# A change to a kernel

A Trainium2 kernel in raw Bass. Each change is traced through the code before it is run; then its result is given, and at the end why.

## The inputs

From the reference program:

~~~python
D_MODEL = 1024
BATCH = 1
SEQ = 256
DEPTH = 2
D_FF = 2816
DN_HEADS = 4
DN_HEAD_DIM = 128
DN_KEY_DIM = DN_HEADS * DN_HEAD_DIM
DN_VAL_DIM = DN_HEADS * DN_HEAD_DIM
DN_CONV = 4
DN_CHUNK = 64
CV_CHANNELS = 512
CV_KERNEL = 31
MLA_HEADS = 4
MLA_Q_LORA = 384
MLA_KV_LORA = 256
MLA_NOPE = 128
MLA_ROPE = 64
MLA_V = 128
ATTN_BLOCK = 128
ROPE_THETA = 10000.0
N_BRANCHES = 3
DEEPNORM_ALPHA = (2 * DEPTH) ** 0.25
DEEPNORM_BETA = (8 * DEPTH) ** -0.25
NORM_EPS = 1e-5
IN_SIZES = (DN_KEY_DIM, DN_KEY_DIM, DN_VAL_DIM, DN_VAL_DIM, DN_HEADS, DN_HEADS,
            2 * CV_CHANNELS, MLA_Q_LORA, MLA_KV_LORA, MLA_ROPE, N_BRANCHES * D_MODEL)
D_IN = sum(IN_SIZES)
N_MIXERS = 2
CONV_WIDTH = 3
ATTN_GROUPS = ((128, 1), (512, 4), (2048, 16))
N_GROUPS = len(ATTN_GROUPS)
HEADS_PER_GROUP = 5
HEAD_DIM = 64
ATTN_WIDTH = N_GROUPS * HEADS_PER_GROUP * HEAD_DIM
N_EXPERTS = 8
TOP_K = 2
D_FF_EXPERT = 2816
RMS_EPS = 1e-6
N_EVEN = (DEPTH + 1) // 2
N_ODD = DEPTH // 2
def setup_inputs(seed=0):
    out = dict(first_inputs(seed))
    for name, value in second_inputs(seed + 1).items():
        if name != "x":
            out[name + "_2"] = value
    return out
def setup_inputs(seed=0):
    import zlib
    import numpy as np
    out = dict(_drawn_inputs(seed))
    spreads = {}
    factors = {'b_gate': 8.0,
     'dn_a_log': 2.888,
     'dn_norm_w': 18.223,
     'cv_glu_b': 7.794,
     'cv_dw_b': 6.033,
     'cv_ln_g': 8.0,
     'cv_ln_b': 8.0,
     'cv_b_pw2': 4.579,
     'mla_q_norm_w': 8.0,
     'mla_kv_norm_w': 8.0}
    for name, (base, spread) in spreads.items():
        noise = np.random.default_rng([zlib.crc32(name.encode()), seed]).standard_normal(out[name].shape)
        drawn = base * np.exp(spread * noise) if base else spread * noise
        out[name] = jnp.asarray(drawn.astype(out[name].dtype))
    for name, factor in factors.items():
        out[name] = (out[name] * factor).astype(out[name].dtype)
    return out
~~~

## The kernel

This version passes the check below. Parts that the changes do not touch are left out, as marked.

~~~python
from contextlib import ExitStack
import numpy as np
import concourse.bass as bass
from concourse import mybir
F32 = mybir.dt.float32
F32R = mybir.dt.float32r
I32 = mybir.dt.int32
ALU = mybir.AluOpType
ACT = mybir.ActivationFunctionType
AX = mybir.AxisListType
P = 128
SEQ, D, DEPTH = 256, 1024, 2
TT = SEQ // P
KD = D // P
# ... lines 15 to 29 left out
PANEL = 512
GATE_PANELS = 3 * D // PANEL
AH, AD, AG, AJ = 15, 64, 3, 5
AW = AH * AD
# ... lines 34 to 49 left out
PI_SAFE = 3.1415925
MIXER_PANELS = (
    [("qkv", [("w_in", 0, D, PANEL * i, PANEL)]) for i in range(3)]
    + [("glu", [("w_in", 0, D, C_GLU + PANEL * i, PANEL)]) for i in range(2)]
    + [("z", [("w_in", 0, D, C_Z, 520)]),
       ("lora", [("w_in", 0, D, C_CQ, PANEL)]),
       ("lora", [("w_in", 0, D, C_CQ + PANEL, C_GATE - C_CQ - PANEL)])]
    + [("gate", [("w_in", 0, D, C_GATE + PANEL * i, PANEL)]) for i in range(GATE_PANELS)]
    + [("cv_out", [("cv_w_pw2", 0, CV, 0, D)]),
       ("dn_out", [("dn_w_o", 0, HEADS * HD, 0, D)]),
       ("mla_up", [("mla_w_uq", 0, QL, 0, HEADS * (NOPE + ROPE)), ("mla_w_ukv", 0, KVL, 0, HEADS * (NOPE + VD))]),
       ("mla_out", [("mla_w_o", 0, HEADS * VD, 0, D)]),
       ("out", [("w_out", 0, D // 2, 0, D)]),
       ("out", [("w_out", D // 2, D // 2, 0, D)])])
SECOND_PANELS = (
    [("conv_in", [("conv_w_in_2", 0, D, PANEL * i, PANEL)]) for i in range(6)]
    + [("conv_out", [("conv_w_out_2", 0, D // 2, 0, D)]), ("conv_out", [("conv_w_out_2", D // 2, D // 2, 0, D)])]
    + [("qk", [("attn_w_qkv_2", 0, D, PANEL * i, min(PANEL, 2 * AW - PANEL * i))]) for i in range(4)]
    + [("v", [("attn_w_qkv_2", 0, D, 2 * AW + 480 * i, 480)]) for i in range(2)]
    + [("attn_out", [("attn_w_o_2", 0, PANEL, 0, D)]),
       ("attn_out", [("attn_w_o_2", PANEL, 384, 0, D), ("attn_w_o_2", 896, 64, 0, D)])])
assert len(MIXER_PANELS) == MIX_USES
COLUMN_USES, ROW_USES = (1, 2, 3, 4, 8, 9, 10, 11, 12, 13), (5, 6)
SPLIT_USES = sorted(COLUMN_USES + ROW_USES)
# ... lines 74 to 86 stand in the diff
    return DEPTH * SECOND_LAYER + 16 * sum(u <= use and u % 2 == use % 2 for u in SECOND_SPLIT)
GATHERED, X_READY = second_half_landed(18), second_half_landed(19)
E_WIDTH, E_STEPS = 512, 6
E_LOADS = 3 * E_STEPS
E_START = (512, 0, 1024, 1536, 2048, 2560)
E_WORDS = KD * E_WIDTH
E_AT = (2 * DEPTH + 1) * NS
E_BASE = E_AT + 1
E_TURNED = 4 * (DEPTH * 3 + 4)
E_ORDER = ["g1", "u1", "d0", "g2", "u2", "d1", "g3", "u3", "d2", "g4", "u4", "d3", "g5", "u5", "d4", "g0", "d5", "u0"]
E_SLOT = dict(g1=0, u1=1, d0=2, g2=3, u2=0, d1=1, g3=2, u3=3, d2=0, g4=1, u4=2, d3=3, g5=0, u5=4, d4=1, d5=5, g0=2, u0=3)
E_AFTER = dict(g1="u5", u1="d4", d0="g0", g2="u0", u2="g1", d1="u1", g3="d0", u3="g2", d2="u2", g4="d1", u4="g3", d3="u3",
               g5="d2", u5="d2", d4="g4", d5="d5", g0="u4", u0="d3")
E_NARROW = ("g5", "u5", "d5")
def expert_cols(s):
    return min(E_WIDTH, FF - s * E_WIDTH)
def load_number(name):
    return 3 + E_ORDER.index(name)
def slot_loads(name):
    own = [m for m in E_ORDER if E_SLOT[m] == E_SLOT[name]]
    return len(own), own.index(name)
PANEL_WORDS = max(sum(-(-rows // P) * cols for _, rows, cols in [(m, r, c) for m, _, r, _, c in pieces])
                  for _, pieces in MIXER_PANELS + SECOND_PANELS)
def landed(use):
    return 16 * sum(len(MIXER_PANELS[u][1]) for u in range(use % 2, use + 1, 2))
LANDED_LAYER = [landed(MIX_USES - 2), landed(MIX_USES - 1)]
def landed_second(use):
    return DEPTH * LANDED_LAYER[use % 2] + 16 * sum(len(SECOND_PANELS[u][1]) for u in range(use % 2, use + 1, 2))
E_IN = [16 * E_AT] * 3 + [16 * 2 * DEPTH * MOD_UNITS] + [landed_second(len(SECOND_PANELS) - 2), landed_second(len(SECOND_PANELS) - 1)]
assert len(SECOND_PANELS) % 2 == 0
def build(nc, a, out):
    with ExitStack() as ctx:
# ... lines 119 to 122 left out
        def v3(tile, at, *dims):
            n = int(np.prod(dims))
            piece = tile[:, at:at + n]
            if len(dims) == 1:
                return piece
            names = "abcd"[:len(dims)]
            return piece.rearrange(f"p ({' '.join(names)}) -> p {' '.join(names)}", **dict(zip(names, dims)))
# ... lines 130 to 141 left out
        HT = sb("HT", [P, KD, SEQ])
# ... lines 143 to 177 left out
        banks = ctx.enter_context(nc.psum_tensor("banks", [P, 8, 512], F32))
# ... lines 179 to 187 left out
        def expert_shape(name):
            cols = expert_cols(int(name[1]))
            return (cols // P, D) if name[0] == "d" else (KD, cols)
# ... lines 191 to 255 left out
        conv_x, attn_x = parts(12288, 2048, KD, SEQ), parts(13824, 2048, KD, SEQ)
        a_v = v3(arena, 0, TT, AW)
        a_qk = v3(arena, 2048, TT, 2 * AW)
        a_rot = v3(arena, 5888, TT, 2 * AW)
# ... lines 260 to 263 left out
        a_o = v3(arena, 19584, TT, AW)
        a_oT = v3(arena, 9728, KD, SEQ)
        a_t = v3(mod_sum, 0, 2, AW)
        a_t2 = v3(mod_unit, 0, 2, AW)
# ... lines 268 to 314 left out
        panel_used = sem("panel_used")
# ... lines 316 to 319 left out
        pair_done, pair_taken = sem("pair_done"), sem("pair_taken")
# ... lines 321 to 354 left out
        slots_taken, scattered, sum_done = sem("slots_taken"), sem("scattered"), sem("sum_done")
        half_high, half_low, half_used, mix_low = weigh_turned, weigh_taken, slots_taken, weigh_ready
# ... lines 357 to 361 left out
        def expert_done(i, name, before=False):
            return i * E_LOADS + load_number(name) + 1 - (E_LOADS if before else 0)
        def expert_half(i, name, h, before=False):
            return E_BASE + expert_done(i, name, before) * 2 - 1 + h
        def mix_half(q):
            use, h = SPLIT_USES[q // 2], q % 2
            if use in ROW_USES:
                cols = 520 if use == 5 else PANEL
                return [v3(t[use % 2], 0, KD, cols)[:, 4 * h:4 * h + 4, 0:512] for t in (panel, panel_rest)] + [v3(mix_high, q % 3 * 2048, 4, 512)]
            return [v3(t[use % 2], 0, KD, PANEL)[:, :, h * SEQ:(h + 1) * SEQ] for t in (panel, panel_rest)] + [v3(mix_high, q % 3 * 2048, KD, SEQ)]
        def second_part(use, h):
            name, (piece,) = SECOND_PANELS[use]
            cols = piece[4]
            q = 2 * SECOND_SPLIT.index(use) + h
            if name == "conv_in":
                return [v3(t[use % 2], 0, KD, cols)[:, :, h * SEQ:(h + 1) * SEQ] for t in (panel, panel_rest)] + [v3(mix_high, q % 3 * 2048, KD, SEQ)]
            return [v3(t[use % 2], 0, KD, cols)[:, 4 * h:4 * h + 4, :] for t in (panel, panel_rest)] + [v3(mix_high, q % 3 * 2048, 4, cols)]
        def second_high_count(use, h):
            return HIGHS + stage_of(use) + 2 * SECOND_SPLIT.index(use) + h + 1
        def second_low_count(use, h):
            return LOWS + 2 * SECOND_SPLIT.index(use) + h + 1
# ... lines 383 to 387 left out
        def _(sp):
# ... lines 389 to 429 left out
            def panel_load(pieces, use, parity, l=None):
                sp.wait_ge(panel_used, use + 1)
                at = 0
                for name, r0, nr, c0, cols in pieces:
                    k = -(-nr // P)
                    src = a[name][bass.ds(l, 1), r0:r0 + nr, c0:c0 + cols] if l is not None else a[name][0:1, r0:r0 + nr, c0:c0 + cols]
                    if nr % P:
                        dst = panel[parity][0:nr, at:at + cols]
                        src = src.rearrange("o p n -> p (o n)")
                    else:
                        dst = v3(panel[parity], at, k, cols)
                        src = src.rearrange("o (k p) n -> p (o k) n", p=P)
                    sp.dma_start(dst, src).then_inc(panel_in[parity], 16)
                    at += k * cols
            def split_load(pieces, use, l):
                name, r0, nr, c0, cols = pieces[0]
                src = a[name][bass.ds(l, 1), r0:r0 + nr, c0:c0 + cols].rearrange("o (k p) n -> p (o k) n", p=P)
                dst = v3(panel[use % 2], 0, KD, cols)
                for h, landed_half in enumerate((panel_in, panel_in_second)):
                    if use in COLUMN_USES and use - 2 in COLUMN_USES:
                        sp.wait_ge(pair_done, l * 22 + (2 * (use - 2) + h + 1 if use < 8 else 2 * (use - 2) + h - 5))
                    else:
                        sp.wait_ge(panel_used, l * MIX_USES + use + 1)
                    part_of = (lambda t: t[:, 4 * h:4 * h + 4, :]) if use in ROW_USES else (lambda t: t[:, :, h * SEQ:(h + 1) * SEQ])
                    sp.dma_start(part_of(dst), part_of(src)).then_inc(landed_half[use % 2], 16)
            def second_split_load(piece, use):
                name, r0, nr, c0, cols = piece
                src = a[name][0:1, r0:r0 + nr, c0:c0 + cols].rearrange("o (k p) n -> p (o k) n", p=P)
                dst = second_part(use, 0)[0], second_part(use, 1)[0]
                for h, landed_half in enumerate((panel_in, panel_in_second)):
                    if use - 2 not in SECOND_SPLIT:
                        sp.wait_ge(panel_used, DEPTH * MIX_USES + use + 1)
                    elif use < 8:
                        sp.wait_ge(pair_done, DEPTH * 22 + 2 * (use - 2) + h + 1)
                    else:
                        sp.wait_ge(half_used, HALVES_USED + 2 * (use - 11) + h + 1)
                    part_of = src[:, :, h * SEQ:(h + 1) * SEQ] if use < 8 else src[:, 4 * h:4 * h + 4, :]
                    sp.dma_start(dst[h], part_of).then_inc(landed_half[use % 2], 16)
            def norm_loads(which, l):
                sp.dma_start(row_g[:], row(a[which + "_g"][bass.ds(l, 1), :])).then_inc(norm_in, 16)
                sp.dma_start(row_b[:], row(a[which + "_b"][bass.ds(l, 1), :])).then_inc(norm_in, 16)
            def param_loads(l):
                def to(at, n, name, pat, **kw):
                    sp.dma_start(rows[at:at + n, 0, :], a[name][bass.ds(l, 1)].rearrange(pat, **kw)).then_inc(param_in, 16)
                to(ROW_GATE, 24, "b_gate", "o (b p) -> (o b) p", p=P)
                to(ROW_CONV, 48, "dn_conv_w", "o j (b p) -> (o j b) p", p=P)
                to(ROW_GLU, 8, "cv_glu_b", "o (b p) -> (o b) p", p=P)
                to(ROW_DWB, 4, "cv_dw_b", "o (b p) -> (o b) p", p=P)
                to(ROW_LNG, 4, "cv_ln_g", "o (b p) -> (o b) p", p=P)
                to(ROW_LNB, 4, "cv_ln_b", "o (b p) -> (o b) p", p=P)
                to(ROW_PW, 8, "cv_b_pw2", "o (b p) -> (o b) p", p=P)
                to(ROW_QN, QB, "mla_q_norm_w", "o (b p) -> (o b) p", p=P)
                to(ROW_KVN, KVB, "mla_kv_norm_w", "o (b p) -> (o b) p", p=P)
                sp.dma_start(rows[0:TAPS * CB, 1, :],
                             a["cv_dw_w"][bass.ds(l, 1)].rearrange("o j (b p) -> (o j b) p", p=P)).then_inc(param_in, 16)
                sp.dma_start(norm_row[:], row(a["dn_norm_w"][bass.ds(l, 1), :])).then_inc(param_in, 16)
                sp.dma_start(head_rows[:, 0:HEADS], row(a["dn_a_log"][bass.ds(l, 1), :])).then_inc(param_in, 16)
                sp.dma_start(head_rows[:, HEADS:], row(a["dn_dt_bias"][bass.ds(l, 1), :])).then_inc(param_in, 16)
            sp.dma_start(H[:], a["x"][0].rearrange("(t p) d -> p t d", p=P)).then_inc(setup_in, 16)
            sp.dma_start(rows[0:96, 0, :], a["mod_b_2"].rearrange("i j (b p) -> (i j b) p", p=P)).then_inc(setup_row, 16)
            sp.dma_start(rows[96:128, 0, :], a["norm_g_2"].rearrange("i j (b p) -> (i j b) p", p=P)).then_inc(setup_row, 16)
            sp.dma_start(rows[0:8, 1, :], a["c_2"].rearrange("o (b p) -> (o b) p", p=P)).then_inc(setup_row, 16)
            sp.dma_start(rows[8:32, 1, :], a["conv_w_2"][0].rearrange("j (b p) -> (j b) p", p=P)).then_inc(setup_row, 16)
# ... lines 493 to 496 left out
            with sp.Fori(0, DEPTH) as l:
# ... lines 498 to 511 left out
                sp.wait_ge(pair_done, l * 22 + 22)
                ffn_loads(of_layer("ffn2_w_gate", l), of_layer("ffn2_w_up", l), of_layer("ffn2_w_down", l), n + NS,
                          (mod[:, 1].rearrange("o (k p) n -> p (o k) n", p=P), l * 2 + 1), lambda: norm_loads("ln3", l))
            for use, (name, pieces) in enumerate(SECOND_PANELS):
                if use in SECOND_SPLIT:
# ... lines 517 to 521 left out
            first = [a[name][0, 0:1].rearrange("o (k p) n -> p (o k) n", p=P) for name in ("moe_w_gate_2", "moe_w_up_2")]
            c = slice(E_START[0], E_START[0] + E_WIDTH)
            sp.wait_ge(panel_used, 2 + DEPTH * MIX_USES + len(SECOND_PANELS))
            for h, landed_half in enumerate((expert_in, expert_in_second)):
                sp.dma_start(half_of(expert_tile("g0"), h), half_of(first[0], h)[:, :, c]).then_inc(landed_half[E_SLOT["g0"]], 16)
            sp.wait_ge(grow_done, 4)
            for h, landed_half in enumerate((expert_in, expert_in_second)):
                sp.dma_start(half_of(expert_tile("u0"), h), half_of(first[1], h)[:, :, c]).then_inc(landed_half[E_SLOT["u0"]], 16)
# ... lines 530 to 618 left out
        mm = nc.tensor.matmul
# ... lines 620 to 622 left out
        def split_mm(out, w, x, start, stop):
            mm(out, w[0], x[0], start=start, stop=False)
            mm(out, w[0], x[1], start=False, stop=False)
            return mm(out, w[1], x[0], start=False, stop=stop)
        def ffn_in(bank, weights):
            for f in range(FB):
                for k in range(KD):
                    last = split_mm(banks[:, bank, f * SEQ:(f + 1) * SEQ], [w[:, k, f * P:(f + 1) * P] for w in weights],
# ... lines 631 to 640 left out
        def down_block(units, weights, f, t, start, stop):
            for c in range(2):
                last = split_mm(banks[:, 2 * t + c, :], [u[:, f, t * P:(t + 1) * P] for u in units],
                                [w[:, f, c * 512:(c + 1) * 512] for w in weights], start, stop)
            return last
        def ffn_down_last(pe, n):
            for t in range(TT):
                for s, units, weights in ((NS - 2, unit_parts, down_parts), (NS - 1, last_unit_parts, last_down_parts)):
# ... lines 649 to 651 left out
                    for f in range(FB):
                        last = down_block(units, weights, f, t, False, s == NS - 1 and f == FB - 1)
                    if t == TT - 1:
                        last.then_inc(down_done, 1)
                    elif s == NS - 1:
                        last.then_inc(tile_done, 1)
        def ffn_down(pe, n, s, first=False, final=False, units=unit_parts, weights=down_parts, width=SEQ):
            pe.wait_ge(down_low, n + s + 2)
            pe.wait_ge(act_ready, n + s + 1)
            for f in range(FB):
                for t in range(width // P):
                    last = down_block(units, weights, f, t, first and f == 0, final and f == FB - 1)
            last.then_inc(down_done, 1)
        def ffn_pe(pe, n, f):
# ... lines 666 to 670 left out
            ffn_down(pe, n, 0, first=True)
# ... lines 672 to 685 left out
        def expert_in_pe(pe, i, name, bank, skipped=0):
            w = expert_parts(name)
            cols = expert_cols(int(name[1]))
            for h in range(2):
                pe.wait_ge(expert_lo, expert_half(i, name, h))
                for k in range(KD // 2 * h, KD // 2 * (h + 1)):
                    last = split_mm(banks[:, bank, 0:cols], [v[:, k, :] for v in slot_x_parts], [v[:, k, :] for v in w], k == 0, k == KD - 1)
# ... lines 693 to 704 left out
        def expert_down_pe(pe, i, s, step, skipped=0):
# ... lines 706 to 708 left out
            def block(f, c):
                return split_mm(banks[:, c, :], [u[:, f, :] for u in slot_unit_parts], [v[:, f, c * 512:(c + 1) * 512] for v in w],
# ... lines 711 to 726 left out
        def expert_pe(pe, i, final=False):
# ... lines 728 to 751 left out
            pe.wait_ge(slots_taken, SLOTS_TAKEN + i + 1)
# ... lines 753 to 778 left out
        def panel_high(act, n, s, landed_, done, tile, weights, high):
            act.wait_ge(landed_, (n + s) * 16 + 16)
            act.wait_ge(done, n + s + 1)
            for half in halves(tile):
                act_fn(weights[0][:, half, :], tile[:, half, :], ACT.Copy).then_inc(high, 1)
# ... lines 784 to 799 left out
        def x_high_act(act, x=x_parts, width=SEQ):
            for half in halves(HT):
                act_fn(x[0][:, half, :], HT[:, half, 0:width], ACT.Copy).then_inc(x_high, 1)
# ... lines 803 to 841 left out
        def expert_act(act, i, weigh_act, gathered_act, slots_act, last=False):
# ... lines 843 to 876 left out
        def ht_act(act, before, t):
            for half in range(2):
                act.wait_ge(turned, before + 2 * t + half + 1)
                act_fn(HT[:, 4 * half:4 * half + 4, t * P:(t + 1) * P],
# ... lines 881 to 886 left out
        def mod_vec(dve, m, j, cols):
            dve.wait_ge(mod_in, (m * MOD_UNITS + j) * 16 + 16)
            ts(mod_sum[:, cols], mod_w[:, 0, :], misc_col[:, 0:1], None, ALU.mult)
            for k in range(1, KD):
                dve.drain()
                stt(mod_sum[:, cols], mod_w[:, k, :], misc_col[:, k:k + 1], mod_sum[:, cols], ALU.mult, ALU.add)
            dve.drain().then_inc(mod_used, 1)
        def panel_low(dve, n, s, high, tile, weights, low):
            for i, half in enumerate(halves(tile)):
                dve.wait_ge(high, (n + s) * 2 + i + 1)
                last = tt(weights[1][:, half, :], tile[:, half, :], weights[0][:, half, :].bitcast(F32), ALU.subtract)
# ... lines 898 to 904 left out
        def x_low_vec(dve, f, x=x_parts, width=SEQ):
            for i, half in enumerate(halves(HT)):
                dve.wait_ge(x_high, f * 2 + i + 1)
                tt(x[1][:, half, :], HT[:, half, 0:width], x[0][:, half, :].bitcast(F32), ALU.subtract).then_inc(x_low, 1)
# ... lines 909 to 917 left out
        def ffn_vec(dve, n, m=None):
            def step(s, final=False):
# ... lines 920 to 923 left out
                elif m is not None:
# ... lines 925 to 956 left out
        def expert_vec(dve, i, last=False):
# ... lines 958 to 998 left out
        def mixer_pe(pe, l):
            def panel_ready(use):
                pe.wait_ge(panel_in[use % 2], l * LANDED_LAYER[use % 2] + landed(use))
                return panel[use % 2]
            def pair_bank(i):
                if i >= 4:
                    pe.wait_ge(pair_taken, l * 23 + i - 3)
                return banks[:, 4 + i % 4, :]
            def half_ready(q):
                pe.wait_ge(half_low, l * MIX_HALVES + q + 1)
                return mix_half(q)[:0:-1]
            def projection(use, first_pair):
                for j in range(2):
                    weights = half_ready(2 * SPLIT_USES.index(use) + j)
                    bank = pair_bank(first_pair + j)
                    for half in range(2):
                        for k in range(KD):
                            last = split_mm(bank[:, half * SEQ:(half + 1) * SEQ], [w[:, k, half * P:(half + 1) * P] for w in weights],
                                            [v[:, k, :] for v in x_parts], k == 0, k == KD - 1)
                    last.then_inc(pair_done, 1)
                    if j == 1:
                        pe.drain().then_inc(panel_used, 1)
# ... lines 1021 to 1027 left out
            def project_tile(tile, j, t):
                for half in range(2):
                    c = (2 * j + half) * P
                    for k in range(KD):
                        last = mm(banks[:, 4 + j, half * SEQ + t * P:half * SEQ + (t + 1) * P], tile[:, k, c:c + P],
                                  HT[:, k, t * P:(t + 1) * P], start=k == 0, stop=k == KD - 1)
# ... lines 1034 to 1039 left out
            first_panel = v3(panel_ready(0), 0, KD, PANEL)
# ... lines 1041 to 1046 left out
            project_tile(first_panel, 0, 1).then_inc(pair_done, 1)
            project_tile(first_panel, 1, 1).then_inc(pair_done, 1)
            pe.drain().then_inc(panel_used, 1)
            pe.wait_ge(mix_low, l + 1)
# ... lines 1051 to 1054 left out
            def row_halves(use, bank):
                for h in range(2):
                    weights = half_ready(2 * SPLIT_USES.index(use) + h)
                    for t in range(TT):
                        for j in range(4):
                            k = 4 * h + j
                            last = split_mm(banks[:, bank + t, :], [v[:, k, t * P:(t + 1) * P] for v in x_parts],
                                            [w[:, j, :] for w in weights], k == 0, k == KD - 1)
                    last.then_inc(half_used, 1)
# ... lines 1064 to 1066 left out
            tile = v3(panel_ready(5), 0, KD, 520)
            for t in range(TT):
                for k in range(KD):
                    mm(small_bank[:, 8 * t:8 * t + 8], HT[:, k, t * P:(t + 1) * P], tile[:, k, 512:520],
                       start=k == 0, stop=k == KD - 1)
            pe.drain().then_inc(panel_used, 1)
            row_halves(6, 2)
            pe.drain().then_inc(panel_used, 1)
            tile = v3(panel_ready(7), 0, KD, 192)
            for t in range(TT):
                for k in range(KD):
                    last = mm(small_bank[:, 16 + 192 * t:208 + 192 * t], HT[:, k, t * P:(t + 1) * P], tile[:, k, :],
                              start=k == 0, stop=k == KD - 1)
            last.then_inc(lora_done, 1)
            pe.drain().then_inc(panel_used, 1)
            pe.wait_ge(pair_taken, l * 23 + 10)
# ... lines 1083 to 1159 left out
            pe.wait_ge(pair_taken, l * 23 + 23)
# ... lines 1161 to 1186 left out
            cv_tile = v3(panel_ready(14), 0, CB, D)
# ... lines 1188 to 1213 left out
            pe.drain().then_inc(panel_used, 1)
# ... lines 1215 to 1220 left out
            tile = v3(panel_ready(15), 0, HEADS, D)
# ... lines 1222 to 1224 left out
            pe.drain().then_inc(panel_used, 1)
# ... lines 1226 to 1232 left out
            tile = panel_ready(16)
# ... lines 1234 to 1256 left out
            pe.drain().then_inc(panel_used, 1)
# ... lines 1258 to 1290 left out
            tile = v3(panel_ready(17), 0, HEADS, D)
# ... lines 1292 to 1294 left out
            pe.drain().then_inc(panel_used, 1)
            for i in range(2):
                tile = v3(panel_ready(18 + i), 0, 4, D)
# ... lines 1298 to 1307 left out
            pe.drain().then_inc(panel_used, 2)
# ... lines 1309 to 1313 left out
        def mixer_act(act, l):
# ... lines 1315 to 1318 left out
            def high(q):
# ... lines 1320 to 1324 left out
                if 11 <= q < 15:
                    act.wait_ge(half_used, l * 4 + q - 10)
                elif q > 2:
                    act.wait_ge(pair_done, l * 22 + (q if q < 11 else q - 4))
                raw_, _, dst = mix_half(q)
                copy(dst, raw_).then_inc(half_high, 1)
            def gate_pair(i):
                act.wait_ge(pair_done, l * 22 + (i if i < 19 else 22))
                for half in range(2):
                    b = 2 * (i - 11) + half
                    dst = HT[:, b - KD, :] if KD <= b < 2 * KD else gates[:, b, :]
                    last = act_fn(dst, banks[:, 4 + i % 4, half * SEQ:(half + 1) * SEQ], ACT.Sigmoid,
                                  bias=pcol[:, ROW_GATE + b:ROW_GATE + b + 1])
                last.then_inc(pair_taken, 1)
            act.drain()
            copy(x_parts[0], HT[:]).then_inc(half_high, 1)
# ... lines 1341 to 1345 left out
            for i in range(6):
                act.wait_ge(pair_done, l * 22 + i + 1)
                copy(raw[:, 2 * i:2 * i + 2, 4:260], banks[:, 4 + i % 4, :].rearrange("p (a b) -> p a b", a=2)).then_inc(pair_taken, 1)
# ... lines 1349 to 1351 left out
            for i in range(6, 10):
                act.wait_ge(pair_done, l * 22 + i + 1)
# ... lines 1354 to 1358 left out
                last.then_inc(pair_taken, 1)
# ... lines 1360 to 1371 left out
            copy(lora[:, :, 512:704], banks[:, 6, 16:400].rearrange("p (t c) -> p t c", t=TT)).then_inc(pair_taken, 1)
# ... lines 1373 to 1495 left out
        def mixer_vec(dve, l):
# ... lines 1497 to 1500 left out
            def low(first, last):
                for q in range(first, last):
                    raw_, rest, high = mix_half(q)
                    dve.wait_ge(half_high, l * MIX_SPLITS + q + 2)
                    tt(rest, raw_, high.bitcast(F32), ALU.subtract).then_inc(half_low, 1)
            dve.wait_ge(half_high, l * MIX_SPLITS + 1)
            tt(x_parts[1], HT[:], x_parts[0].bitcast(F32), ALU.subtract).then_inc(mix_low, 1)
# ... lines 1508 to 1534 left out
            dve.wait_ge(pair_taken, l * 23 + 6)
# ... lines 1536 to 1547 left out
            dve.wait_ge(pair_taken, l * 23 + 10)
            tt(glu_pad[:, :, 32:32 + SEQ], glu_a, glu_s, ALU.mult)
            def taps(first, last):
                for j in range(first, last):
# ... lines 1552 to 1656 left out
            for i in range(5):
# ... lines 1658 to 1667 left out
                elif i < 4:
# ... lines 1669 to 1688 left out
            for c in range(4):
# ... lines 1690 to 1705 left out
                for half in range(2):
                    b = 2 * c + half
                    last = stt(merged[:, b, :], banks[:, 4 + c, half * SEQ:(half + 1) * SEQ], pcol[:, ROW_PW + b:ROW_PW + b + 1],
                               HT[:, b, :], ALU.add, ALU.mult)
# ... lines 1710 to 1774 left out
        PAIRS, TAKEN = DEPTH * 22, DEPTH * 23
        @block.tensor
        def _(pe):
            for s in (gate_done, up_done, down_done):
                pe.drain().then_inc(s, 1)
            pe.drain().then_inc(panel_used, 2)
# ... lines 1781 to 1791 left out
                mixer_pe(pe, l)
                turn_h(pe, l * 6 + 4, fill=4)
                spin(0, 2)
                ffn_pe(pe, n + NS, l * 2 + 1)
                pe.wait_ge(norm_done, l * 6 + 7)
                mod_pe(pe, l * 2 + 1, banks[:, 0, 0:24]).then_inc(mod_col_done, 1)
            def norm_pe(j):
                spin(5, (4, 4, 4, 4)[j])
                for t in range(TT):
                    pe.wait_ge(norm_done, 2 * (NORMS + 1 + j) + t + 1)
                    for q in range(4):
                        for half in range(2):
                            b = 2 * q + half
                            last = turn(banks[:, 4 + q, half * SEQ + t * P:half * SEQ + (t + 1) * P], x_norm[:, t, b * P:(b + 1) * P])
                        if t == TT - 1:
                            last.then_inc(turned, 1)
                pe.wait_ge(diag_ready, j + 1)
                for i in range(2):
                    last = mm(banks[:, i, :], ones[:], diag[:, 4 * i:4 * i + 4, :].rearrange("p b c -> p (b c)"), start=True, stop=True)
                last.then_inc(grow_done, 1)
                pe.wait_ge(ht_ready, 4 * (DEPTH + 1 + j))
                pe.wait_ge(grow_ready, j + 1)
            def panel_ready(use):
                pe.wait_ge(panel_in[use % 2], landed_second(use))
# ... lines 1816 to 1840 stand in the diff
            pe.wait_ge(conv_ready, 1)
            for i in range(2):
                tile = v3(panel_ready(6 + i), 0, 4, D)
                for t in range(TT):
                    for k in range(4):
                        for c in range(2):
                            last = mm(banks[:, 2 * t + c, :], conv_o[:, 4 * i + k, t * P:(t + 1) * P], tile[:, k, c * 512:(c + 1) * 512],
                                      start=i == 0 and k == 0, stop=i == 1 and k == 3)
                    if i == 1 and t == 0:
                        last.then_inc(tile_done, 1)
            pe.drain().then_inc(mix_done, 1)
            pe.drain().then_inc(panel_used, 2)
            norm_pe(1)
# ... lines 1854 to 1870 stand in the diff
                for half in range(2):
                    b = 2 * (q % 4) + half
                    n = min(P, AW - b * P)
                    c = (q // 4) * AW + b * P
                    for t in range(TT):
                        last = turn(banks[0:n, q, half * SEQ + t * P:half * SEQ + (t + 1) * P], a_rot[:, t, c:c + n])
                last.then_inc(a_turned, 1)
            pe.wait_ge(a_qk_ready, 8)
            for h in range(AH):
                if h >= 8:
                    pe.wait_ge(a_masked, h - 7)
                r, b = slice((h % 2) * AD, (h % 2 + 1) * AD), h // 2
                mm(banks[:, h % 8, 0:P], a_qT[r, b, 0:P], a_kT[r, b, 0:P], start=True, stop=True)
                mm(banks[:, h % 8, P:3 * P], a_qT[r, b, P:], a_kT[r, b, :], start=True, stop=True).then_inc(a_scored, 1)
            pe.wait_ge(a_masked, AH)
            spin(0, 8)
            for h in range(AH + 1):
                if h < AH:
                    pe.wait_ge(a_exp, h + 1)
                    if h >= 4:
                        pe.wait_ge(a_pT_ready, h - 3)
                    for i in range(3):
                        last = turn(banks[:, 4 + h % 4, i * P:(i + 1) * P], a_s[:, h, i * P:(i + 1) * P])
                    last.then_inc(a_pT_done, 1)
# ... lines 1895 to 1904 left out
            for q in range(4):
                for half in range(2):
                    b = 2 * q + half
                    n = min(P, AW - b * P)
# ... lines 1909 to 1912 left out
            tiles = [v3(panel_ready(14 + i), 0, 4, D) for i in range(2)]
            for t in range(TT):
                for k in range(KD):
                    n = min(P, AW - k * P)
# ... lines 1917 to 1922 left out
            pe.drain().then_inc(panel_used, 2)
            norm_pe(3)
            for t in range(TT):
                for k in range(KD):
                    last = mm(banks[:, 6, t * NE:(t + 1) * NE], HT[:, k, t * P:(t + 1) * P], router[:, k, :], start=k == 0, stop=k == KD - 1)
# ... lines 1928 to 1948 left out
        def _(act):
# ... lines 1950 to 1978 left out
            def norm_act(j, high=False):
                rms_act(j)
                for q in range(4):
                    act.wait_ge(turned, 4 * (NORMS + j) + q + 1)
                    for half in range(2):
                        b = 2 * q + half
                        last = act_fn(HT[:, b, :], banks[:, 4 + q, half * SEQ:(half + 1) * SEQ], ACT.Identity,
                                      scale=mod_scale[:, b:b + 1], bias=mod_col[:, 24 * j + b:24 * j + b + 1])
                    last.then_inc(ht_ready, 1)
                    if high and q % 2:
                        half = halves(HT)[q // 2]
                        act.drain()
                        act_fn(x_parts[0][:, half, :], HT[:, half, :], ACT.Copy).then_inc(x_high, 1)
                act.wait_ge(grow_done, j + 1)
                for i in range(2):
                    last = act_fn(gate_row[:, i * 512:(i + 1) * 512], banks[:, i, :], ACT.Copy)
                last.then_inc(grow_ready, 1)
            def second_x(stage, x):
                act.drain()
                act_fn(x[0], HT[:], ACT.Copy).then_inc(half_high, 1)
            def second_high(use, h):
                q = 2 * (use - 1 if use < 8 else use - 9) + h
                if h == 0:
                    act.wait_ge(panel_in[use % 2], landed_second(use))
                else:
                    act.wait_ge(panel_in_second[use % 2], second_half_landed(use))
                if q > 2 and use < 8:
                    act.wait_ge(pair_done, PAIRS + q)
                elif q > 2:
                    act.wait_ge(half_used, HALVES_USED + q - 2)
# ... lines 2009 to 2035 stand in the diff
                act_fn(dst[:, 6, :], banks[:, bank, 0:SEQ], ACT.Copy)
                return act_fn(dst[0:AW % P, 7, :], banks[0:AW % P, bank, SEQ:], ACT.Copy)
            for q in range(8):
                act.wait_ge(a_turned, q + 1)
                blocks_act(a_qT if q < 4 else a_kT, q, q % 4).then_inc(a_qk_ready, 1)
            act.wait_ge(a_max, 1)
            act_fn(a_up, a_up, ACT.Exp)
            for h in range(AH):
                for t in range(TT):
                    i = t * AH + h
                    s = a_s[:, h, 0:P] if t == 0 else a_s[:, h, P:]
                    act_fn(s, s, ACT.Exp, scale=A_SCALE, bias=a_neg[:, i:i + 1], accum_out=a_sum[:, i:i + 1])
                act.drain().then_inc(a_exp, 1)
            for q in range(4):
                act.wait_ge(a_oT_done, q + 1)
                blocks_act(a_oT, 4 + q, q).then_inc(a_oT_ready, 1)
            norm_act(3)
            act.wait_ge(route_exp, 1)
            act_fn(r_exp, r_exp, ACT.Exp).then_inc(route_exp, 1)
            def gathered_act(i):
                act.wait_ge(gathered, GATHERED + i + 1)
                for b in range(KD):
                    last = act_fn(HT[:, b, 0:P], banks[:, 6 + b // 4, (b % 4) * P:(b % 4 + 1) * P], ACT.Identity,
# ... lines 2059 to 2082 left out
        def _(dve):
# ... lines 2084 to 2112 left out
                    dve.wait_ge(std_ready, (NORMS + j) * TT + t + 1)
                    nc.vector.reciprocal(spread[:, t, 1:2], spread[:, t, 0:1])
                    dve.drain()
                    ts(x_norm[:, t, :], H[:, t, :], spread[:, t, 1:2], None, ALU.mult).then_inc(norm_done, 1)
            def residual(j, src, tile=None, whole=None):
                dve.wait_ge(grow_ready, j + 1)
                if j + 1 < 4:
                    norm_start(j + 1)
                for t in range(TT):
                    if t == 0 and tile is not None:
                        dve.wait_ge(tile_done, tile)
                    if t == 1 and whole is not None:
                        dve.wait_ge(*whole)
                    tt(ffn_tmp[:], src[:, t, :], gate_row[:], ALU.mult)
                    dve.drain()
                    tt(H[:, t, :], H[:, t, :], ffn_tmp[:], ALU.add)
                    dve.drain().then_inc(var_ready, 1)
            def second_x_low(stage, x):
                dve.wait_ge(half_high, HIGHS + 2 * SECOND_SPLIT.index(STAGE_FIRST[stage]) + stage + 1)
                tt(x[1], HT[:], x[0].bitcast(F32), ALU.subtract).then_inc(mix_low, 1)
            def second_low(use, h):
                raw_, rest, high = second_part(use, h)
                dve.wait_ge(half_high, second_high_count(use, h))
                tt(rest, raw_, high.bitcast(F32), ALU.subtract).then_inc(half_low, 1)
# ... lines 2137 to 2144 stand in the diff
                nc.vector.tensor_reduce(hot, ident[:].rearrange("p (m r) -> p r m", r=r), AX.X, ALU.add)
                dve.drain()
                ts(hot, hot, 1.0, -MASKED, ALU.subtract, ALU.mult)
                dve.drain()
                nc.vector.tensor_copy(band[:, g, :, :].rearrange("p i (m r) -> p (i m) r", r=r),
# ... lines 2150 to 2158 stand in the diff
                dve.wait_ge(pair_done, PAIRS + 8 + i + 1)
                tt(v_pad[:, two, 4:260], banks[:, 4 + i, :].rearrange("p (a b) -> p a b", a=2), c_conv[:, two, :], ALU.mult)
                for j in range(3):
                    dve.drain()
                    for b in (2 * i, 2 * i + 1):
                        w = misc_col[:, 8 + 8 * j + b:9 + 8 * j + b]
                        if j == 0:
                            ts(conv_o[:, b, :], v_pad[:, b, 2:2 + SEQ], w, None, ALU.mult)
                        else:
# ... lines 2168 to 2175 stand in the diff
            gate_vec(dve, FFN2, 0)
            x_low_vec(dve, FFNS - 1)
# ... lines 2178 to 2185 stand in the diff
                sin = sine[:, 1, t:t + 1, :].to_broadcast([P, 2 * AH, HALF])
                p0, p1, p2, p3 = [x.rearrange("p (h c) -> p h c", c=HALF) for x in (a_t[:, 0, :], a_t[:, 1, :], a_t2[:, 0, :], a_t2[:, 1, :])]
                x1, x2 = src[:, :, 0:HALF], src[:, :, HALF:]
                dve.drain()
                tt(p0, x1, cos, ALU.mult)
                tt(p1, x2, sin, ALU.mult)
                tt(p2, x2, cos, ALU.mult)
                tt(p3, x1, sin, ALU.mult)
                dve.drain()
                tt(dst[:, :, 0:HALF], p0, p1, ALU.subtract)
                tt(dst[:, :, HALF:], p2, p3, ALU.add).then_inc(a_rotated, 1)
            dve.wait_ge(setup_done, 1)
            for h in range(AH):
                dve.wait_ge(a_scored, h + 1)
                tt(a_s[:, h, :], banks[:, h % 8, 0:3 * P], band[:, h // AJ, :, :].rearrange("p i c -> p (i c)"), ALU.add).then_inc(a_masked, 1)
            dve.drain()
            nc.vector.tensor_reduce(a_neg[:, 0:AH], a_s[:, :, 0:P], AX.X, ALU.max)
            nc.vector.tensor_reduce(a_neg[:, AH:], a_s[:, :, P:], AX.X, ALU.max)
            dve.drain()
            ts(a_neg, a_neg, -A_SCALE, None, ALU.mult)
            dve.drain()
            for t in range(TT):
                own = a_neg[:, t * AH:(t + 1) * AH]
                low = a_low[:, t * AJ:(t + 1) * AJ]
# ... lines 2210 to 2384 left out
~~~

## The check

Each version is built for the chip and then run in the instruction-level simulator with its race detector on. The run must end, and the outputs must be finite and agree with the reference within bounds. A version can fail by a data race, a semaphore race, a deadlock, NaN or inf, wrong values, a read of memory that it has not written, or a refusal by the build. The simulator fills memory that was never written with NaN and refuses most reads of bytes that still belong to an earlier tile.

## Change 1, to the kernel above

~~~diff
--- before.py
+++ after.py
@@ -74,13 +74,13 @@
 MIX_HALVES = 2 * len(SPLIT_USES)
 MIX_SPLITS = MIX_HALVES + 1
 SECOND_LAYER = 16 * len(SPLIT_USES) // 2
-SECOND_SPLIT = (1, 2, 3, 4, 5)
-STAGE_FIRST = (1,)
+SECOND_SPLIT = (9, 10, 11, 12, 13)
+STAGE_FIRST = (9,)
 SECOND_HALVES = 2 * len(SECOND_SPLIT)
 HIGHS, LOWS, X_LOWS = DEPTH * MIX_SPLITS, DEPTH * MIX_HALVES, DEPTH
 WEIGH_TURNED, WEIGH_TAKEN, WEIGH_READY = HIGHS + SECOND_HALVES + len(STAGE_FIRST), LOWS + SECOND_HALVES, X_LOWS + len(STAGE_FIRST)
 HALVES_USED = DEPTH * 4
-SLOTS_TAKEN = HALVES_USED + 0
+SLOTS_TAKEN = HALVES_USED + 10
 def stage_of(use):
     return sum(first <= use for first in STAGE_FIRST)
 def second_half_landed(use):
@@ -1816,25 +1816,16 @@
                 return panel[use % 2]
             norm_pe(0)
             for use in range(6):
-                if use == 0:
-                    tile = v3(panel_ready(use), 0, KD, PANEL)
-                if use == 1:
-                    pe.wait_ge(mix_low, X_LOWS + stage_of(use))
+                tile = v3(panel_ready(use), 0, KD, PANEL)
                 for j in range(2):
                     i = 2 * use + j
-                    if use:
-                        pe.wait_ge(half_low, second_low_count(use, j))
-                        weights = second_part(use, j)[:0:-1]
                     if i >= 4:
                         pe.wait_ge(pair_taken, TAKEN + i - 3)
                     for half in range(2):
                         c = (2 * j + half) * P
                         for k in range(KD):
-                            dst = banks[:, 4 + i % 4, half * SEQ:(half + 1) * SEQ]
-                            if use:
-                                last = split_mm(dst, [w[:, k, half * P:(half + 1) * P] for w in weights], [v[:, k, :] for v in conv_x], k == 0, k == KD - 1)
-                            else:
-                                last = mm(dst, tile[:, k, c:c + P], HT[:, k, :], start=k == 0, stop=k == KD - 1)
+                            last = mm(banks[:, 4 + i % 4, half * SEQ:(half + 1) * SEQ], tile[:, k, c:c + P], HT[:, k, :],
+                                      start=k == 0, stop=k == KD - 1)
                     last.then_inc(pair_done, 1)
                 pe.drain().then_inc(panel_used, 1)
             spin(0, 4)
@@ -1854,17 +1845,31 @@
             spin(2, 1)
             ffn_pe(pe, FFN2, FFNS - 1)
             norm_pe(2)
-            for i in range(12):
-                use, t = 8 + i // 2, i % 2
-                cols = min(PANEL, 2 * AW - PANEL * (i // 2)) if i < 8 else AW // 2
-                tile = v3(panel_ready(use), 0, KD, cols)
-                if i >= 4:
-                    pe.wait_ge(pair_taken, TAKEN + 8 + i - 3)
+            tile = v3(panel_ready(8), 0, KD, PANEL)
+            for t in range(TT):
                 for k in range(KD):
-                    last = mm(banks[:, 4 + i % 4, 0:cols], HT[:, k, t * P:(t + 1) * P], tile[:, k, :], start=k == 0, stop=k == KD - 1)
+                    last = mm(banks[:, 4 + t, :], HT[:, k, t * P:(t + 1) * P], tile[:, k, :], start=k == 0, stop=k == KD - 1)
                 last.then_inc(pair_done, 1)
-                if t == 1:
-                    pe.drain().then_inc(panel_used, 1)
+            pe.drain().then_inc(panel_used, 1)
+            pe.wait_ge(mix_low, X_LOWS + stage_of(9))
+            for use in range(9, 14):
+                first = 2 * (use - 8)
+                cols = SECOND_PANELS[use][1][0][4]
+                if first >= 4:
+                    pe.wait_ge(pair_taken, TAKEN + 8 + first - 2)
+                for h in range(2):
+                    pe.wait_ge(half_low, second_low_count(use, h))
+                    weights = second_part(use, h)[:0:-1]
+                    for t in range(TT):
+                        for j in range(4):
+                            k = 4 * h + j
+                            last = split_mm(banks[:, 4 + (first + t) % 4, 0:cols], [v[:, k, t * P:(t + 1) * P] for v in attn_x],
+                                            [w[:, j, :] for w in weights], k == 0, k == KD - 1)
+                        if h == 1 and t == 0:
+                            last.then_inc(pair_done, 1)
+                    last.then_inc(half_used, 1)
+                pe.drain().then_inc(pair_done, 1)
+                pe.drain().then_inc(panel_used, 1)
             pe.wait_ge(a_rotated, TT)
             pe.wait_ge(pair_taken, TAKEN + 8 + 12)
             for q in range(8):
@@ -2009,27 +2014,29 @@
                 raw_, _, high = second_part(use, h)
                 act_fn(high, raw_, ACT.Copy).then_inc(half_high, 1)
             norm_act(0)
-            second_x(0, conv_x)
-            second_high(1, 0)
-            second_high(1, 1)
             for i in range(8):
                 act.wait_ge(pair_done, PAIRS + i + 1)
                 dst = b_conv if i < 4 else c_conv
                 act_fn(dst[:, 2 * (i % 4):2 * (i % 4) + 2, :], banks[:, 4 + i % 4, :].rearrange("p (a b) -> p a b", a=2), ACT.Copy).then_inc(pair_taken, 1)
-                if i:
-                    second_high(1 + (i + 1) // 2, (i + 1) % 2)
-            second_high(5, 1)
             act.wait_ge(mix_done, DEPTH + 1)
             gate_act(act, FFN2, 0)
             norm_act(1, True)
             ffn_act(act, FFN2)
             norm_act(2)
+            second_x(1, attn_x)
+            for q in range(3):
+                second_high(9 + q // 2, q % 2)
             for i in range(12):
                 act.wait_ge(pair_done, PAIRS + 12 + i + 1)
                 use, t = i // 2, i % 2
                 cols = min(PANEL, 2 * AW - PANEL * use) if i < 8 else AW // 2
                 dst = a_qk[:, t, use * PANEL:use * PANEL + cols] if i < 8 else a_v[:, t, (use - 4) * cols:(use - 3) * cols]
                 act_fn(dst, banks[:, 4 + i % 4, 0:cols], ACT.Copy).then_inc(pair_taken, 1)
+                if i == 1:
+                    second_high(10, 1)
+                elif t == 1 and use < 4:
+                    second_high(use + 10, 0)
+                    second_high(use + 10, 1)
             def blocks_act(dst, bank, q):
                 if q < 3:
                     return act_fn(dst[:, 2 * q:2 * q + 2, :], banks[:, bank, :].rearrange("p (a b) -> p a b", a=2), ACT.Copy)
@@ -2137,8 +2144,6 @@
             dve.drain().then_inc(var_ready, TT)
             norm_start(0)
             norm_vec(0)
-            second_x_low(0, conv_x)
-            second_low(1, 0)
             for g in (1, 2):
                 r = DILATIONS[g]
                 hot = mod_unit[:, KD * P + 16 * g:KD * P + 16 * g + r]
@@ -2150,9 +2155,6 @@
                                       hot.rearrange("p (o r) -> p o r", o=1).to_broadcast([P, 3 * P // r, r]))
             dve.drain().then_inc(angle_ready, 1)
             nc.vector.memset(v_pad[:, :, 0:4], 0.0)
-            for q in range(1, 9):
-                second_low(1 + q // 2, q % 2)
-            dve.drain()
             dve.wait_ge(pair_taken, TAKEN + 8)
             for i in range(4):
                 two = slice(2 * i, 2 * i + 2)
@@ -2168,8 +2170,6 @@
                             stt(conv_o[:, b, :], v_pad[:, b, 2 + j:2 + j + SEQ], w, conv_o[:, b, :], ALU.mult, ALU.add)
                 dve.drain()
                 last = tt(conv_o[:, two, :], conv_o[:, two, :], b_conv[:, two, :], ALU.mult)
-                if i == 0:
-                    second_low(5, 1)
             last.then_inc(conv_ready, 1)
             residual(0, acc, NORMS + 1, (mix_done, DEPTH + 1))
             norm_vec(1)
@@ -2178,8 +2178,13 @@
             ffn_vec(dve, FFN2)
             residual(1, acc, NORMS + 2, (down_done, FFN2 + NS + 1))
             norm_vec(2)
+            second_x_low(0, attn_x)
+            for q in range(9):
+                second_low(9 + q // 2, q % 2)
             dve.wait_ge(pair_taken, TAKEN + 8 + 8)
             for t in range(TT):
+                if t:
+                    second_low(13, 1)
                 src = a_qk[:, t, :].rearrange("p (h c) -> p h c", c=AD)
                 dst = a_rot[:, t, :].rearrange("p (h c) -> p h c", c=AD)
                 cos = cosine[:, 1, t:t + 1, :].to_broadcast([P, 2 * AH, HALF])
~~~

### Trace

1. Hunks in order.
 - Constants: `SECOND_SPLIT` becomes 9 to 13, `STAGE_FIRST` (9,), `SLOTS_TAKEN` HALVES_USED+10.
 - PE conv uses 0 to 5: plain `mm` on `panel` and `HT`, banks 4 to 7.
 - PE attention: use 8 plain. Uses 9 to 13 run in row halves with `attn_x`, `mix_high` and `panel_rest`, incrementing `half_used`, `pair_done` and `panel_used`.
 - ACT: conv highs removed; `second_x(1, attn_x)` and ten highs added around the twelve copies.
 - DVE: conv lows and one drain removed; `second_x_low(0, attn_x)`, nine lows, and `second_low(13, 1)` inside the rotation loop added.
 - The load function `second_split_load` is unchanged but now takes its `use >= 9` branches.

2. Constants. There are twelve split uses, so MIX_HALVES=24, MIX_SPLITS=25, HIGHS=50, LOWS=48, X_LOWS=2 and HALVES_USED=8. `second_x` raises `half_high` to 51, and `second_x_low` waits for 50+0+0+1=51. High (9,0) makes 52, and `second_high_count(9,0)`=50+1+0+0+1=52. High (13,1) makes 61=WEIGH_TURNED. Lows run 49 to 58, matching `second_low_count` and WEIGH_TAKEN. `mix_low` reaches 3, which is what PE waits for. `half_used` ends at 18=SLOTS_TAKEN. The argument `stage` of `second_x` is unused, so 1 against 0 is harmless.

3. Landing counts. SECOND_LAYER=96. `second_half_landed(9)`=192+16, (11)=224, (13)=240; (10)=208, (12)=224. GATHERED and X_READY stay 224 and 240, since both old and new sets hold two even and three odd uses. `panel_in` receives 16 per use either way, so `landed_second` holds.

4. `pair_done` and `panel_used`. Conv gives 8, use 8 gives 2, and each of uses 9 to 13 gives one after h=1,t=0 and one on the drain: 12 in all. ACT waits PAIRS+12+i+1; the hidden layout of the other four increments (lines 2158 on show conv waiting PAIRS+8+..., old behaviour waited the same PAIRS+12 here) is not altered, because conv and attention each still give the number they gave. `panel_used` still gets one per use.

5. Banks. Use 9 takes banks 6 and 7, with no reuse. Use 10 (`first`=4) takes 4 and 5 and waits TAKEN+8+2, so copies 0 and 1 are done. Use 13 (`first`=10) takes 6 and 7 after TAKEN+8+8, that is copy 7. The two token tiles accumulate in different banks, so the start at k=0 of one clears no bits of the other. The t=0 bank is read by ACT only after its last matmul has signalled; t=1 by the drain. No bank collision.

6. Could the engines wait in a ring? ACT issues highs (9,0), (9,1), (10,0). After copy 1 it issues (10,1), q=3, which needs `half_used` 9 = PE's (9,0). After copy 3: (11,0) needs 10 and (11,1) needs 11 = PE's (10,0), whose low and `pair_taken` +2 are already available. After copy 5: (12,0) needs 12, (12,1) needs 13 = (11,0), whose bank wait +4 is met by copy 3. After copy 7: (13,0) needs 14, (13,1) needs 15 = (12,0), whose bank wait +6 is met by copy 5. DVE runs nine lows, then waits +8+8 (copy 7), rotates t=0 and runs low (13,1) before PE needs it. The chain moves forward everywhere; no deadlock.

7. `mix_high` slots. High q rewrites slot q%3, last read by half q-3. The wait `HALVES_USED + q - 2` counts exactly halves 0 to q-3. Each slot is at most 4*512=2048 words. Closed by that wait.

8. `attn_x`. Its parts start at arena word 13824. ACT writes after `norm_act(2)`, so after the FFN2 residual and turns. DVE writes the low part after 51, PE reads after `mix_low` 3. Aliases in lines 260-263 are left out. The next visible writer, `a_s`, waits `a_scored`, which PE raises after these projections.

9. The loads. Uses 9 and 10 wait `panel_used` 50 and 51, so uses 7 and 8 are finished. Uses 11 to 13 take the last branch: `half_used >= HALVES_USED + 2*(use-11) + h + 1`. Is one consumed half enough to free the words of the next half? The dividing word depends on `cols`, because `v3(t[use % 2], 0, KD, cols)[:, 4*h:4*h+4, :]` places half h at words 4*h*cols.
 - Use 9: cols 512, halves [0,2048) and [2048,4096).
 - Use 11: cols min(512, 1920-1536)=384, halves [0,1536) and [1536,3072).
 - Use 13: cols 480, halves [0,1920) and [1920,3840).
 
 11 over 9: half 0 lies within 9's half 0 (wait 9); half 1 goes after 10. Good. 12 (480) over 10 (512): [0,1920) lies in [0,2048) after 11; [1920,3840) after 12. Good.
 13 over 11: half 0 writes `panel[1]` words 0 to 1919 after `half_used` 8+4+0+1=13. Value 13 is PE's (11,0) only. Words 1536 to 1919 belong to (11,1).

10. Does anything else order those words? They are written by the DMA of (11,1), read by ACT `second_high(11,1)` and read by DVE `second_low(11,1)`. PE's (11,0) waits only for `second_low_count(11,0)` and for `pair_taken` of copy 3. ACT issues high (11,1) after high (11,0), and DVE runs low (11,1) after low (11,0), so both may still be reading when 13 appears. Only PE's (11,1), value 14, implies them. SP's intervening waits for use 12 are 11 and 12, lower still. The (11,1) DMA's landing is also unknown to SP at 13, and by the Trainium skill's page on DMA, two DMAs through the same engine are not ordered; so write against write is open as well.

11. `panel_rest[1]`: low (13,0) writes words 0 to 1919 of it while PE may read (11,1). High (13,0), q=8, waits `half_used` 14, so PE's (11,1) is done first. That copy is protected; the raw panel is not, since the DMA uses 13. Lines 517-521 that dispatch the loads are left out; the printed load function contains no further wait.

12. Conv without split: `panel_ready(use)` waits full landing, `HT` comes through `ht_ready` in `norm_pe`, and ACT and DVE no longer touch conv halves. Removed lows and the drain leave no waiter. `conv_o` and `v_pad` keep their own drains and `pair_taken` +8. Operand kinds are those the mixer already uses.

13. Forecast. Counts, banks and slots agree. The fault is the load of use 13 half 0, 1920 words wide, gated by the release of a half only 1536 words wide. It collides with the unordered DMA, ACT read and DVE read of words 1536 to 1919 in `panel[1]`. On typical timing the values may well come out right, since PE's (11,0) takes a while, but a race detector should report the unordered pair. A data race is expected; the remaining doubt is the hidden dispatch lines and how strictly order is judged.

Verdict before the run: it fails with a data race (chance of passing: 30 in 100).

### Result

The version failed with a data race.

~~~text
RaceCondition: Single-core race (core 0)
WRITE(panel1) without proper synchronization with prior op READ(panel_rest1_51) which is PE instruction #10588, but this WRITE is only synchronized with PE instructions through #10574. The current op is SDMA packets on HWDGE queue of SP (qSPDynamicHW) engines 0,1,2,3,4,5,6,7,8,9,10,11,12,13,14,15 (#342 on engine 0).
Prior Instruction I-5732 :  PE Matmult out=[dt.float32@banks_set+3584:[[4096, 128], [1, 384]]] in=[dt.float32r@panel_rest1_51_set+1536:[[4352, 128], [1, 384]], dt.float32r@ffn_arena_49_set+14976:[[21552, 128], [1, 128]]] start_tensor_calc=False stop_tensor_calc=False tile_size=(128, 128) tile_position=(0, 0) 
Current Instruction I-643 :  SP DMACopy wait:S[slots_taken]>=13 out=[dt.float32@panel1_set:[[4352, 128], [480, 4], [1, 480]]] in=[dt.float32@in_attn_w_qkv_2_dram_set+2400:[[2880, 128], [368640, 4], [1, 480]]] queue=qSPDynamicHW mode=Copy oob_is_err=True cce_op=AluOpType.bypass single_packet=False ant_dge_precooked=True  update:S[panel1_in]+=16
~~~

## Trying a fix

Steps 9 and 10 found this: wait 13 admits the 480-column load of use 13, while the named Matmult is (11,1) at k=4, t=1, reading word 1536 of `panel_rest1_51`, likely `panel1`'s own bytes. Both halves must wait for 14; uses 11 and 12 are sound.

~~~diff
--- before.py
+++ after.py
@@ -463,5 +463,5 @@
                         sp.wait_ge(pair_done, DEPTH * 22 + 2 * (use - 2) + h + 1)
                     else:
-                        sp.wait_ge(half_used, HALVES_USED + 2 * (use - 11) + h + 1)
+                        sp.wait_ge(half_used, HALVES_USED + 2 * (use - 11) + (h if use < 13 else 1) + 1)
                     part_of = src[:, :, h * SEQ:(h + 1) * SEQ] if use < 8 else src[:, 4 * h:4 * h + 4, :]
                     sp.dma_start(dst[h], part_of).then_inc(landed_half[use % 2], 16)
~~~

Value 14 comes from the last matmul of (11,1), which follows that half's landing, ACT read and DVE subtraction, so words 0 to 1919 are free. No ring arises: PE reaches (11,1) without any load of use 13, and no count changes. The remaining risk is a later fault that this one hid, such as an arena alias in the left-out lines between the early rotation and uses 12 and 13. Chance of passing: 84 in 100.

The patched version passed the check.

The pass confirms that moving the wait of (13,0) to 14 removes the race; the patched version was not run on a chip. It cures the fault: 14 is the lowest `half_used` value that covers every overwritten word. It gives up the overlap of that load with PE's (11,1). The guess that `panel_rest1_51` shares `panel1`'s bytes fits the message; its declaration is left out. The feared arena fault did not appear in this run.

## Why change 1 failed

Deciding rule, from the overview skill page: engines are ordered only by semaphores, and unsynced access to the same memory is a hazard. A chip could thus read new weights in place of the residue; not run.

Before the change, uses 8 to 13 were unsplit and `panel_load` waited on `panel_used`; the split uses 1 to 5 all had 512 columns.

The trace in hindsight. The forecast of a data race was right, and steps 9 and 10 decided it. Step 10 rightly left the half's DMA, ACT and DVE accesses unordered at 13, but the reported pair is the PE read.

Step 4 is false in "Conv gives 8": six uses of two pairs give 12, so the "other four increments" are not hidden and PAIRS+12 follows from the printed loop.

Step 11 is false in "That copy is protected": the message shows the load into `panel1` unordered with PE's read of `panel_rest1_51`, so the residue is exposed to the same load.

Step 8 rested on left-out arena lines. The pass of the patched version settles the dispatch doubt of steps 11 and 13: moving this one wait was enough for the check.

To carry over. When a ring of half-buffers is extended to panels of unequal width, compute each half's word range for the new use and the use it replaces, and check that the wait covers every old half the new range touches, under every name that may share those bytes.
